# A change to a kernel

A Trainium2 kernel in raw Bass. Each change is traced through the code before it is run; then its result is given, and at the end why.

## The inputs

From the reference program:

~~~python
D_MODEL = 1024
BATCH = 1
SEQ = 256
DEPTH = 1
CHUNK = 64
Q_BLOCK = 128
A_HEADS = 8
A_HEAD_DIM = D_MODEL // 16
A_WIDTH = A_HEADS * A_HEAD_DIM
POOL_WINDOWS = (2, 4, 8, 16)
POOL_GROUPS = len(POOL_WINDOWS)
POOL_WIDTH = D_MODEL // 4
POOL_GROUP_DIM = POOL_WIDTH // POOL_GROUPS
CONV_WIDTH = D_MODEL // 4
CONV_K = 3
N_BRANCH = 3
MIX_WIDTH = A_WIDTH + POOL_WIDTH + CONV_WIDTH
D_FF = 4 * D_MODEL
RMS_EPS = 1e-6
NEG_INF = -1e30
IN_COLS = 3 * A_WIDTH + A_HEADS + POOL_WIDTH + 3 * CONV_WIDTH + N_BRANCH * D_MODEL
MIX_WIDTH_2 = D_MODEL
HEAD_DIM = 64
A_WIDTH_2 = D_MODEL // 4
B_WIDTH = D_MODEL // 2
C_WIDTH = D_MODEL // 4
A_HEADS_2 = A_WIDTH_2 // HEAD_DIM
B_HEADS = B_WIDTH // HEAD_DIM
C_GROUPS = C_WIDTH // HEAD_DIM
IN_COLS_2 = 2 * A_WIDTH_2 + 3 * B_WIDTH + 2 * C_WIDTH
CHUNK_2 = 128
MOBA_BLOCK = 256
MOBA_TOPK = 3
Q_BLK = 64
CONV_WIDTH_2 = 31
MEM_LEN = 256
X_HEADS = 4
X_HEAD_DIM = D_MODEL // X_HEADS
D_FF_2 = 4 * D_MODEL
EPS = 1e-6
def setup_inputs(seed=0):
    out = dict(first_inputs(seed))
    for name, value in second_inputs(seed + 1).items():
        if name != "x":
            out[name + "_2"] = value
    return out
def setup_inputs(seed=0):
    import zlib
    import numpy as np
    out = dict(_drawn_inputs(seed))
    spreads = {}
    factors = {'g_mix_post': 2.904,
     'g_ff_pre': 2.889,
     'g_ff_post': 3.222,
     'b_f': 64.0,
     'pool_scale': 2.904,
     'gate_ln_g_2': 14.076,
     'gate_ln_b_2': 35.165,
     'b_s_2': 25.903,
     'b_dw_2': 3.026,
     'conv_gn_b_2': 20.365,
     'conv_gn_g_2': 4.137,
     'post_ffn_g_2': 2.732}
    for name, (base, spread) in spreads.items():
        noise = np.random.default_rng([zlib.crc32(name.encode()), seed]).standard_normal(out[name].shape)
        drawn = base * np.exp(spread * noise) if base else spread * noise
        out[name] = __import__('jax').numpy.asarray(drawn.astype(out[name].dtype))
    for name, factor in factors.items():
        out[name] = (out[name] * factor).astype(out[name].dtype)
    return out
~~~

## The kernel

This version passes the check below. Parts that the changes do not touch are left out, as marked.

~~~python
from contextlib import ExitStack, contextmanager
import numpy as np
import concourse.bass as bass
import concourse.mybir as mybir
from concourse.alu_op_type import AluOpType as ALU
F32 = mybir.dt.float32
F32R = mybir.dt.float32r
ACT = mybir.ActivationFunctionType
AX = mybir.AxisListType
P = 128
D = 1024
S = 256
NT = S // P
KD = D // P
UK = 2
UN = 512
RING = 4
NEG = -1e30
EPS = 1e-6
NH, DH = 8, 64
XH, XD = 4, 256
WINDOWS = (2, 4, 8, 16)
TAPS3, TAPS31 = 3, 31
# ... lines 24 to 27 left out
COL_AT = dict(zip([n for n, _ in COLUMNS], np.cumsum([0] + [k for _, k in COLUMNS]).tolist()))
N_COLS = sum(k for _, k in COLUMNS)
G_MEM, G_MIX, B_ADA, G_FF, G_MIX2, G_X2, G_FF2 = (COL_AT[n] for n in (
    "mem_g_2", "g_mix_pre", "b_ada", "g_ff_pre", "pre_mix_g_2", "pre_x_g_2", "pre_ffn_g_2"))
W_DW, W_CONV, C_POOL, C_BDW, C_GNG, C_GNB = (COL_AT[n] for n in (
    "w_dw_2", "conv_w", "pool_scale", "b_dw_2", "conv_gn_g_2", "conv_gn_b_2"))
class Counter:
    def __init__(self, sem):
        self.sem, self.n, self.turn, self.per = sem, 0, None, 0
    def value(self):
        return self.n if self.turn is None else self.turn * self.per + self.n
def done(instruction, counter):
    instruction.then_inc(counter.sem, 1)
    counter.n += 1
    return (counter, counter.value())
def wait(engine, *marks):
    for counter, value in marks:
        engine.wait_ge(counter.sem, value)
@contextmanager
def loop(nc, turns, rates):
    starts = {c: c.n for c in rates}
    with nc.Fori(0, turns) as turn:
        for c, per in rates.items():
            c.turn, c.per = turn, per
        yield turn
        for c, per in rates.items():
            assert c.n - starts[c] == per, (c.n - starts[c], per)
    for c, per in rates.items():
        c.turn, c.n = None, starts[c] + per * turns
def as_f32(ap):
    return ap.bitcast(F32)
# ... lines 59 to 61 left out
def emit(nc, t, out, ctx):
# ... lines 63 to 73 left out
    h_f32 = sb("h_f32", [KD, S])
    h_hi = sb("h_hi", [KD, S], F32R)
    h_lo = sb("h_lo", [KD, S], F32R)
    br_hi = sb("branch_hi", [KD, S], F32R)
    br_lo = sb("branch_lo", [KD, S], F32R)
    mem_k = sb("mem_k", [KD, S])
    mem_v = sb("mem_v", [NT, D])
    gates = sb("gates", [3 * KD, S])
# ... lines 82 to 84 left out
    mix = sb("mix", [KD, S])
    soft = sb("softmax", [2, 384])
# ... lines 87 to 89 left out
    pad_u = sb("pad_u", [2, 30 + S])
    win_a = gates[:, 12:14].rearrange("p a s -> p (a s)")
    win_b = gates[:, 14:16].rearrange("p a s -> p (a s)")
    ident = sb("ident", [P])
# ... lines 94 to 98 left out
    cols = sb("vector_columns", [N_COLS])
    half = sb("minus_half", [2])
    adacol = sb("ada_cols", [32])
    silu_c = sb("silu_c", [KD])
    stat = sb("stat", [32])
# ... lines 104 to 118 left out
    bank = [ctx.enter_context(nc.psum_tensor(f"bank{b}", [P, UN], F32)) for b in range(8)]
# ... lines 120 to 123 left out
    used = ctx.enter_context(nc.semaphore("used"))
    ada_used = ctx.enter_context(nc.semaphore("ada_used"))
    PE, AC, VE, PO = counter("pe_done"), counter("act_done"), counter("dve_done"), counter("pool_done")
    def arrivals(name):
        c = counter(name)
        def start(engine, dst, src):
            engine.dma_start(dst, src).then_inc(c.sem, 16)
# ... lines 131 to 133 left out
    def AV(ins):
        return done(ins, VE)
    def AA(ins):
        return done(ins, AC)
    def then_v(ins):
        m = done(ins, VE)
        wait(dve, m)
        return m
# ... lines 142 to 156 left out
    def load_slabs(u0, slabs, w, c0=0, ada0=None):
# ... lines 158 to 170 left out
    def load_pairs(u0, pairs, w, ada0, c0=0):
# ... lines 172 to 208 left out
    FF_STEPS = 8
# ... lines 210 to 220 left out
    for c0 in (2048, 512, 1024, 0, 1536):
# ... lines 222 to 228 left out
    def then_p(ins):
        m = done(ins, PO)
        wait(pool, m)
        return m
# ... lines 233 to 238 left out
    def ada_op():
# ... lines 240 to 242 left out
        unit, k = a * RING + kc // UK, kc % UK
        acc = ada_acc[:, a % 4, :]
        if k == 0:
            dve.wait_ge(ada_in[unit % 2], 16 * (unit // 2 + 1))
        w = ada_raw[:, unit % 2, k, :]
        if kc == 0:
            if ada_sum["free"][a % 4]:
                wait(dve, ada_sum["free"][a % 4])
            ins = dve.tensor_scalar(acc, w, silu_c[:, 0:1], None, ALU.mult)
        else:
            wait(dve, ada_sum["last"])
            ins = dve.scalar_tensor_tensor(out=acc, in0=w, scalar=silu_c[:, kc:kc + 1], in1=acc,
                                           op0=ALU.mult, op1=ALU.add)
        ada_sum["last"] = AV(ins)
        if k == UK - 1:
            wait(dve, ada_sum["last"])
# ... lines 259 to 263 left out
    def split(u, slot):
        first = isinstance(u, int) and u < RING
        act.wait_ge(raw_in[slot], (u - slot) * (16 // RING) + 16)
        if not first:
            act.wait_ge(used, u - (RING - 1))
        act.copy(hi[:, slot], raw[:, slot]).then_inc(hi_done, 1)
        dve.wait_ge(hi_done, u + 1)
        dve.tensor_tensor(lo[:, slot], raw[:, slot], as_f32(hi[:, slot]), ALU.subtract).then_inc(lo_done, 1)
    def split_next():
        if split_at[0] < UNITS:
            split(split_at[0], split_at[0] % RING)
            n = split_at[0] // RING
# ... lines 276 to 284 stand in the diff
            wait(pe, *bank_free[b])
            bank_free[b] = []
    def three_passes(out_ap, a_hi, a_lo, b_hi, b_lo, start, stop, skip=False):
        pe.matmul(out_ap, a_hi, b_hi, start=start, stop=False, skip_group_check=skip)
        pe.matmul(out_ap, a_hi, b_lo, start=False, stop=False, skip_group_check=skip)
        return pe.matmul(out_ap, a_lo, b_hi, start=False, stop=stop, skip_group_check=skip)
    def unit_tokens(slot, k0, in_hi, in_lo, outs, first, last, cols=slice(0, UN), start_first=True):
        for k in range(UK):
            for tt in range(NT):
                tok = slice(tt * P, tt * P + P)
                mm = three_passes(outs[tt], in_hi[:, k0 + k, tok], in_lo[:, k0 + k, tok], hi[:, slot, k, cols],
                                  lo[:, slot, k, cols], first and k == 0 and (start_first or tt == 0),
                                  last and k == UK - 1, skip=True)
        return mm
    def unit_features(slot, k0, in_hi, in_lo, banks, first, last, tiles=4):
        for k in range(UK):
            for f in range(tiles):
                o = banks[f // 2][:, (f % 2) * S:(f % 2) * S + S]
                fc = slice(f * P, f * P + P)
                mm = three_passes(o, hi[:, slot, k, fc], lo[:, slot, k, fc], in_hi[:, k0 + k, :], in_lo[:, k0 + k, :],
# ... lines 305 to 320 left out
    def slab(kind, in_hi, in_lo, between=None, before=None, finish=None):
        b0 = 2 * parity[0]
        parity[0] ^= 1
        claim(b0, b0 + 1)
        for j in range(RING):
            if before:
                before(j)
            result = next_unit(kind, UK * j, in_hi, in_lo, [bank[b0], bank[b0 + 1]] if kind is unit_features
                      else [bank[b0][:, :], bank[b0 + 1][:, :]], first=(j == 0), last=(j == RING - 1),
                      finish=(lambda ps: finish(b0, ps)) if j == RING - 1 else None)
            if between:
                between(j)
        return result
    wait(act, cols_in)
    silu_ok = AA(act.activation(silu_c[:, :], cols[:, 0:KD], ACT.Silu))
    def rstd_of(sumsq, tmp, out_ap, n, ready):
        wait(pool, *ready)
        then_p(pool.tensor_scalar(tmp, sumsq, 1.0 / n, EPS, ALU.mult, ALU.add))
        return then_p(pool.tensor_tensor(out_ap, tmp, half[:, 0:out_ap.shape[1]], ALU.pow))
    NORM = gates[:, 0:8].rearrange("p a s -> p (a s)").rearrange("p (a d) -> p a d", a=NT)
    JUNK = gates[:, 20:24].rearrange("p a s -> p (a s)")
    def pre_norm(src, ready):
        normed = []
        for tt in range(NT):
            wait(act, *ready[tt])
            sq = AA(act.activation(JUNK, src[:, tt, :], ACT.Square, accum_out=stat[:, tt:tt + 1]))
            wait(act, sq)
            rs = rstd_of(stat[:, tt:tt + 1], stat[:, 2 + tt:3 + tt], stat[:, 4 + tt:5 + tt], D, [sq])
            wait(dve, *ready[tt], rs)
            normed.append(AV(dve.tensor_scalar(NORM[:, tt, :], src[:, tt, :], stat[:, 4 + tt:5 + tt], None, ALU.mult)))
# ... lines 351 to 368 stand in the diff
            for k in (2 * b, 2 * b + 1):
                m = AV(dve.scalar_tensor_tensor(out=dst_lo[:, k, :], in0=chunk_ps(k), scalar=gain[:, k:k + 1],
                                                in1=as_f32(dst_hi[:, k, :]), op0=ALU.mult, op1=ALU.subtract))
# ... lines 372 to 382 stand in the diff
            else:
                f32.append(AV(dve.tensor_scalar(h_f32[:, k, :], chunk_ps(k), gain[:, k:k + 1], shift[:, k:k + 1],
                                                ALU.mult, ALU.add)))
            bank_free[4 + k // 2] = [f32[k]]
        marks = [split_act(slice(k, k + 2), f32[k + 1]) for k in range(0, KD, 2)]
        return lambda k: marks[k // 2]
    def split_act(ks, ready, src=None, dst_hi=None, dst_lo=None):
        src = h_f32 if src is None else src
        dst_hi = h_hi if dst_hi is None else dst_hi
        dst_lo = h_lo if dst_lo is None else dst_lo
# ... lines 393 to 405 stand in the diff
        return buf[:, k:k + 2].rearrange("p a s -> p (a s)")
    wait(act, cols_in)
    wait(dve, cols_in)
    wait(pe, ident_ok)
    turned = turn(pre_norm(mem, mem_in))
    wait(dve, silu_ok)
    split_next()
    m_ready = gain_and_split(turned, cols[:, G_MEM:G_MEM + KD], br_hi, br_lo)
    for _ in range(RING - 1):
        split_next()
    then_p(pool.memset(ones[:, :], 1.0))
# ... lines 417 to 436 left out
    for g, w in enumerate(WINDOWS):
        s = 64 * (g % 2)
        then_p(pool.memset(rcount[s:s + 64, g // 2, 16:S], 1.0 / w))
        then_p(pool.tensor_scalar(cnt16[s:s + 64, g // 2, :], cnt16[s:s + 64, 2, :], float(w), None, ALU.min))
    pool_consts = then_p(pool.memset(pad_u[:, :, :], 0.0))
    wait(pool, small_in)
    wsT_ok = then_p(pool.affine_select(out=ws_T[:, :, :], in_=ws_T[:, :, :], compare_op=ALU.is_ge, fill=0.0, base=0,
                                       pattern=[[0, 4], [1, P]], channel_multiplier=-1))
    def wait_chunks(ready_of):
        return lambda j: wait(pe, ready_of(UK * j))
# ... lines 447 to 453 stand in the diff
            x_turned = turn(x_normed)
    wait(dve, pool_consts)
    rcount_ok = AV(dve.reciprocal(rcount[:, :, 0:16], cnt16[:, 0:2, :]))
    def ada_columns(slot, n_slabs, b, c0):
        for s in range(n_slabs):
            for j in range(4):
                mm = pe.matmul(bank[b][:, c0 + 4 * s + j:c0 + 4 * s + j + 1], ada_acc[:, slot + s, j * P:j * P + P],
                               ones[:, 0:1], start=True, stop=True, skip_group_check=True)
        return done(mm, PE)
    def load_row(dst, name, c0=0, group=None):
        return (group or arrivals(name + "_row_in"))(act, dst, t[name][0:1, c0:c0 + D].broadcast_to([P, D]))
    def ada_row(slot, dst, gain_in, b0):
        claim(b0, b0 + 1)
        for s in range(2):
            mm = pe.matmul(bank[b0 + s][:, :], ones[:, :], ada_acc[:, slot + s, :], start=True, stop=True)
        ps = done(mm, PE)
        wait(dve, ps, gain_in)
        for s in range(2):
            cs = slice(s * UN, s * UN + UN)
            added = AV(dve.tensor_tensor(dst[:, cs], dst[:, cs], bank[b0 + s][:, :], ALU.add))
            wait(dve, added)
            bank_free[b0 + s] = [added]
# ... lines 476 to 482 stand in the diff
        assert ada_sum["slab"] == 4
        wait(pe, ada_sum["ready"][3])
        b = 2 * parity[0]
        claim(b)
# ... lines 487 to 489 left out
        m = then_v(dve.tensor_tensor(adacol[:, 0:16], bank[b][:, 0:16], cols[:, B_ADA:B_ADA + 16], ALU.add))
        bank_free[b] = [m]
        m = then_v(dve.scalar_tensor_tensor(out=adacol[:, 8:16], in0=adacol[:, 8:16], scalar=1.0,
                                            in1=cols[:, G_MIX:G_MIX + KD], op0=ALU.add, op1=ALU.mult))
        wait(act, m)
# ... lines 495 to 501 stand in the diff
    k_ok = slab(unit_features, h_hi, h_lo,
         finish=evac_to(lambda i: pair(kT, 2 * i)))
    claim(4)
    wait(pe, small_in)
    for tt in range(NT):
        for k in range(KD):
            mm = pe.matmul(bank[4][:, tt * NH:tt * NH + NH], h_f32[:, k, tt * P:tt * P + P], w_fl[:, k, :],
                           start=(k == 0), stop=(k == KD - 1))
    fl_ps = done(mm, PE)
    wait(dve, fl_ps, small_in)
    for tt in range(NT):
# ... lines 513 to 526 left out
    v_ok = slab(unit_tokens, h_hi, h_lo,
         finish=evac_to(lambda i: v_tok[:, i, :]))
# ... lines 529 to 538 left out
    class HeadPair:
# ... lines 540 to 548 left out
        def scores(self, first_waits):
            g, soft = self.g, self.soft
            claim(*self.logit_banks)
            wait(pe, *first_waits)
            for e, tt, c0, c1 in self.parts():
                rows_ = slice(64 * e, 64 * e + 64)
                b = bank[self.logit_banks[e]]
                mm = pe.matmul(b[:, c0:c1], qT[rows_, g, tt * P:tt * P + P], kT[rows_, g, 0:c1 - c0],
                               start=True, stop=not self.forget)
                if self.forget:
                    head = 2 * g + e
                    mm = pe.matmul(b[:, c0:c1], nlogf8[:, 0, head:head + 1].to_broadcast([P, P]),
                                   upper[:, 0:c1 - c0], start=False, stop=(tt == 0))
                    if tt == 1:
                        mm = pe.matmul(b[:, c0 + P:c1], nlogf8[:, 1, head:head + 1].to_broadcast([P, P]),
                                       upper[:, 0:P], start=False, stop=True)
            ps = done(mm, PE)
            wait(dve, ps)
            for e, tt, c0, c1 in self.parts():
                dst, src_ps = soft[:, e, c0:c1], bank[self.logit_banks[e]][:, c0:c1]
                keys = slice(P, S) if tt == 0 else slice(0, S)
                if self.forget:
                    m = AV(dve.scalar_tensor_tensor(out=dst, in0=src_ps, scalar=cum8[:, tt, 2 * g + e:2 * g + e + 1],
                                                    in1=mask[:, keys], op0=ALU.add, op1=ALU.add))
                else:
                    slope = 2.0 ** (-8.0 * (2 * g + e + 1) / NH)
                    m = AV(dve.scalar_tensor_tensor(out=dst, in0=dist[:, keys], scalar=8.0 * slope, in1=src_ps,
                                                    op0=ALU.mult, op1=ALU.add))
                bank_free[self.logit_banks[e]] = [m]
            wait(dve, m)
            for e, tt, c0, c1 in self.parts():
# ... lines 580 to 590 stand in the diff
            wait(dve, self.exp_ok)
            m = AV(dve.reciprocal(self.rsum, self.rsum))
            wait(act, m)
            for e, tt, c0, c1 in self.parts():
                i = 2 * e + tt
                m = AA(act.activation(self.soft[:, e, c0:c1], self.soft[:, e, c0:c1], ACT.Copy,
                                      scale=self.rsum[:, i:i + 1]))
            self.prob_ok = m
        def turn(self):
            claim(*self.banks)
            wait(pe, self.prob_ok)
            for e in range(2):
                for c in range(0, 3 * P, P):
                    mm = pe.transpose(bank[self.banks[e]][:, c:c + P], self.soft[:, e, c:c + P], ident[:, :])
            ps = done(mm, PE)
            wait(act, ps)
            m0 = AA(act.copy(self.turned[:, 0, :], bank[self.banks[0]][:, 0:384]))
            wait(dve, ps)
            m1 = AV(dve.tensor_copy(self.turned[:, 1, :], bank[self.banks[1]][:, 0:384]))
            bank_free[self.banks[1]] = [m1]
            self.turned_ok = [m0, m1]
        def attend(self, v_ready):
            wait(pe, *self.turned_ok, *v_ready)
            for e in range(2):
                vc = slice((2 * self.g + e) * DH, (2 * self.g + e) * DH + DH)
                o = bank[self.banks[0]][64 * e:64 * e + 64]
                pT = self.turned[:, e, :]
                pe.matmul(o[:, 0:P], v_tok[:, 0, vc], pT[:, 0:P], start=True, stop=True)
                pe.matmul(o[:, P:S], v_tok[:, 0, vc], pT[:, P:S], start=True, stop=False)
                mm = pe.matmul(o[:, P:S], v_tok[:, 1, vc], pT[:, S:S + P], start=False, stop=True)
            self.branch_ok = to_branch(self.banks[0], slice(0, S), self.g, done(mm, PE))
    def to_branch(b, cols, tile, ps, scale=None, n=1):
# ... lines 623 to 645 left out
    pairs1 = [HeadPair(g, soft, probT_pair, True, (4, 5), (6, 7)) for g in range(4)]
    att1_waits = [*q_ok, *k_ok, cum_ok, upper_ok, mask_ok]
# ... lines 648 to 651 left out
    row_in = load_row(rowtmp[:, :], "g_mix_post", 0, mix_rows)
    gate_rows = []
    def make_gate_m_row(j):
        if j == 1:
            assert ada_sum["slab"] >= 6
# ... lines 657 to 664 stand in the diff
    PADW = 16
    for tile in range(2):
        then_p(pool.memset(win_a[:, 0:PADW], 0.0))
        then_p(pool.memset(win_b[:, 0:PADW], 0.0))
        then_p(pool.tensor_copy(pad_u[:, tile, PADW:PADW + S], mix[:, tile, :]))
        src = pad_u[:, tile, 0:PADW + S]
        bufs = (win_a, win_b)
        for step in range(2 * tile + 2):
            shift = 2 ** step
            last_step = step == 2 * tile + 1
            rows_ = slice(64, P) if last_step else slice(0, P)
            dst = bufs[step % 2]
# ... lines 677 to 686 left out
    wait(pool, *mixB_ok)
    conv_y = gates[:, 16:18]
    for tile in range(2):
        tap = gates[:, 12 + tile, :]
# ... lines 691 to 693 left out
        for k in range(TAPS3):
            wcol = cols[:, W_CONV + 2 * k + tile:W_CONV + 2 * k + tile + 1].to_broadcast([P, S])
            then_p(pool.tensor_tensor(tap if k else conv_y[:, tile, :], pad_u[:, tile, k:k + S], wcol, ALU.mult))
            if k:
                then_p(pool.tensor_tensor(conv_y[:, tile, :], conv_y[:, tile, :], tap, ALU.add))
        conv_ok = then_p(pool.tensor_tensor(conv_y[:, tile, :], conv_y[:, tile, :], mix[:, 4 + tile, :], ALU.mult))
    def gate_tiles(s):
        def take(b0, ps):
            wait(act, ps)
            if s == 3:
                wait(act, conv_br)
            for i in range(2):
                m = AA(act.activation(pair(gates, 4 * s + 2 * i), bank[b0 + i][:, :], ACT.Sigmoid))
# ... lines 707 to 724 stand in the diff
            claim(b)
            wait(pe, ada_sum["ready"][7])
            ps = ada_columns(2, 2, b, 0)
            ada_sum["free"][2:4] = [ps] * 2
            wait(dve, ps)
            m = AV(dve.tensor_tensor(adacol[:, 16:24], bank[b][:, 0:8], cols[:, B_ADA + 24:B_ADA + 32], ALU.add))
            bank_free[b] = [m]
        if s == 2:
            claim(7)
            wait(pe, pool_in, wpool_in, wp_zero)
            for tile in range(2):
                mm = pe.matmul(bank[7][:, tile * S:tile * S + S], wpool[:, tile, :], pooled[:, tile, :],
                               start=True, stop=True)
            ps = done(mm, PE)
            for tile in range(2):
                pool_ok = to_branch(7, slice(tile * S, tile * S + S), 4 + tile, ps,
                                    scale=cols[:, C_POOL + tile:C_POOL + tile + 1])
                wait(act, pool_ok)
            conv_br = split_to_branch(conv_y, 6, 2, conv_ok)
        if s == 3:
            wait(act, row0_ok)
            ff_rows = arrivals("ff_rows_in")
            load_row(rows[:, 1, :], "b_ada", 5 * D, ff_rows)
            row1_in = load_row(rowtmp[:, :], "g_ff_post", 0, ff_rows)
# ... lines 749 to 755 stand in the diff
                wait(pe, *([pr.branch_ok for pr in pairs1] if br == 0 else [pool_ok] if br == 1 else [conv_br]))
            for j in units:
                next_unit(unit_features, UK * j, br_hi, br_lo, [bank[b] for b in banks], first=(j == units[0]),
                          last=(j == units[-1]))
            ps = used_up_to(at[0])
            wait(dve, ps, gates_ok)
            for i, b in enumerate(banks):
                g = pair(gates, KD * br + 4 * n + 2 * i)
                if br == 0:
                    m = AV(dve.tensor_tensor(pair(h_f32, 4 * n + 2 * i), g, bank[b][:, :], ALU.mult))
                else:
                    m = AV(dve.tensor_tensor(g, g, bank[b][:, :], ALU.mult))
                bank_free[b] = [m]
# ... lines 769 to 780 stand in the diff
    wait(pe, ada_sum["ready"][9])
    ps = ada_columns(0, 2, 4, 0)
    wait(dve, ps)
    m = then_v(dve.tensor_tensor(adacol[:, 24:32], bank[4][:, 0:8], cols[:, B_ADA + 32:B_ADA + 40], ALU.add))
    bank_free[4] = [m]
    ffcols = then_v(dve.scalar_tensor_tensor(out=adacol[:, 24:32], in0=adacol[:, 24:32], scalar=1.0,
                                             in1=cols[:, G_FF:G_FF + KD], op0=ALU.add, op1=ALU.mult))
    def post_half(n, banks, ps, row, row_ok):
        wait(act, ps)
        wait(dve, row_ok)
        for tt in range(NT):
# ... lines 792 to 808 left out
    def out_projection(in_hi, in_lo, row, row_ok, before=None):
        for n in range(2):
            half_done = slab(unit_tokens, in_hi, in_lo, before=before if n == 0 else None,
                             finish=lambda b0, ps: post_half(n, (b0, b0 + 1), ps, row, row_ok))
        return post_sum(*half_done)
    x_ok = out_projection(h_hi, h_lo, rows[:, 0, :], row0_ok, before=lambda j: wait(pe, merged_ok[j]))
    def feed_forward(name, ready_of, row, row_ok):
        made = counter(name + "_made")
        first_used = at[0]
        hid = h_f32[:, 0:4]
        split_f = counter(name + "_relu")
        def w1_slab(u, before=None):
            for q in range(RING):
# ... lines 822 to 824 left out
                unit_features(q, UK * q, h_hi, h_lo, [bank[0], bank[1]], first=(q == 0),
                              last=(q == RING - 1)).then_inc(used, 1)
                split_ahead(u + q, q)
        def split_ahead(u, slot):
            if isinstance(u, int) and u + RING >= UNITS:
                return
            split(u + RING, slot)
            if isinstance(u, int):
                split_at[0] = u + RING + 1
        def take_hidden(j, u_end):
            act.wait_ge(used, u_end)
            if not (isinstance(j, int) and j == 0):
                act.wait_ge(made.sem, j)
            for i in range(2):
                act.activation(pair(hid, 2 * i), bank[i][:, :], ACT.Relu).then_inc(split_f.sem, 1)
            for i in range(2):
                dve.wait_ge(split_f.sem, j * 2 + (i + 1))
# ... lines 842 to 867 stand in the diff
        w1_slab(u, before=lambda q: wait(pe, ready_of(UK * q)))
# ... lines 869 to 892 stand in the diff
        return post_sum(*half_done[1])
    VE_PER_STEP = 6
    wait(act, ffcols)
    h_ready = affine_and_split(turn(pre_norm(x, x_ok)), adacol[:, 24:32], adacol[:, 16:24])
    row_post_mix = load_row(rows[:, 0, :], "post_mix_g_2")
    assert ada_sum["slab"] == A_SLABS
    wait(pe, ada_sum["ready"][A_SLABS - 1])
    _, row1_ok = ada_row(2, rows[:, 1, :], row1_in, 2)
# ... lines 901 to 905 left out
    def take_glu(b0, ps):
        sig = gates[:, 16:18]
        wait(act, ps)
        sig_ok = AA(act.activation(pair(gates, 16), bank[b0 + 1][:, :], ACT.Sigmoid))
        bank_free[b0 + 1] = [sig_ok]
        wait(dve, sig_ok, pad_zero)
        for tile in range(2):
            m = AV(dve.tensor_tensor(pad_u[:, tile, TAPS31 - 1:], bank[b0][:, tile * S:tile * S + S],
                                     sig[:, tile, :], ALU.mult))
        bank_free[b0] = [m]
        return m
# ... lines 917 to 922 stand in the diff
        def emit_tap():
            wait(dve, tap_marks[-1])
            if k == 0:
                ins = dve.tensor_scalar(conv_y[:, 0, :], pad_u[:, 0, 0:S], tap_column(0, 0), cols[:, C_BDW:C_BDW + 1],
                                        ALU.mult, ALU.add)
            else:
                ins = dve.scalar_tensor_tensor(out=conv_y[:, 0, :], in0=pad_u[:, 0, k:k + S], scalar=tap_column(k, 0),
                                               in1=conv_y[:, 0, :], op0=ALU.mult, op1=ALU.add)
            tap_marks.append(AV(ins))
        return emit_tap
# ... lines 933 to 943 stand in the diff
    wait(dve, dist_ok)
    def floats(a, b):
        return gates[:, a:b].rearrange("p a s -> p (a s)").rearrange("p (e c) -> p e c", e=2)
    pairs2 = [HeadPair(g, floats(3 * g, 3 * g + 3), probT_pair if g % 2 == 0 else floats(12, 15), False,
# ... lines 948 to 954 stand in the diff
        v_gelu = AA(act.activation(pair(mix, 2), bank[b0 + 1][:, :], ACT.Gelu))
        bank_free[b0], bank_free[b0 + 1] = [u_ok], [v_gelu]
        return u_ok, v_gelu
    def gate_norm():
        wait(dve, late["gelu"][1], small_in)
        for tt in range(NT):
# ... lines 961 to 972 stand in the diff
            then_v(dve.tensor_tensor(vg[:, tt, :], vg[:, tt, :], ln_rows[:, 0, :], ALU.mult))
            late["v"] = then_v(dve.tensor_tensor(vg[:, tt, :], vg[:, tt, :], ln_rows[:, 1, :], ALU.add))
    def gate_mix():
        b = 2 * parity[0]
        claim(b)
        wait(pe, late["v"], wsT_ok)
        for h in range(4):
            for tt in range(NT):
                c0 = (h // 2) * S + tt * P
                mm = pe.matmul(bank[b][64 * (h % 2):64 * (h % 2) + 64, c0:c0 + P], vg[:, tt, h * 64:h * 64 + 64],
                               ws_T[:, h, :], start=True, stop=True)
        ps = done(mm, PE)
        wait(dve, ps, late["gelu"][0])
        for tile in range(2):
            for tt in range(NT):
                c = slice(tt * P, tt * P + P)
                m = AV(dve.tensor_tensor(ya[:, tile, c], bank[b][:, tile * S + tt * P:tile * S + tt * P + P],
                                         bs_row[:, tile, :], ALU.add))
        bank_free[b] = [m]
        wait(dve, m)
        m = then_v(dve.tensor_tensor(ya, ya, u_T, ALU.mult))
        late["ya"] = split_to_branch(ya, 4, 2, m)
# ... lines 995 to 1001 stand in the diff
        wait(dve, ps, tap_marks[-1], conv1_ok)
        cen = then_v(dve.tensor_tensor(conv2, conv2, bank[NORM_BANK][:, :], ALU.subtract))
        wait(act, cen)
        late["squares"] = AA(act.activation(sq2, conv2, ACT.Square))
    def conv_norm():
        wait(pe, late["squares"])
        ps = done(pe.matmul(bank[NORM_BANK][:, :], blockmean[:, :], sq2, start=True, stop=True), PE)
# ... lines 1009 to 1018 stand in the diff
            m = AA(act.activation(conv_y[:, tile, :], conv_y[:, tile, :], ACT.Silu,
                                  bias=cols[:, C_GNB + tile:C_GNB + tile + 1],
                                  scale=cols[:, C_GNG + tile:C_GNG + tile + 1]))
        late["yc"] = split_to_branch(conv_y, 6, 2, m)
    p0, p1, p2, p3 = pairs2
    def start_pair(pr):
# ... lines 1025 to 1034 stand in the diff
    b0 = 2 * parity[0]
    parity[0] ^= 1
    claim(b0, b0 + 1)
    def unit_mixed(slot, k0, first, last):
        unit_features(slot, k0, h_hi, h_lo, [bank[b0]], first, last, tiles=2)
        return unit_tokens(slot, k0, h_hi, h_lo, [bank[b0 + 1][:, 0:S], bank[b0 + 1][:, S:2 * S]], first, last,
                           cols=slice(S, 2 * S), start_first=False)
    for j in range(RING):
        late["gelu"] = next_unit(unit_mixed, UK * j, first=(j == 0), last=(j == RING - 1),
                                 finish=(lambda ps: take_gelu(b0, ps)) if j == RING - 1 else None)
        follow(j)
    v_ok = slab(unit_tokens, h_hi, h_lo, between=lambda j: follow(RING + j), finish=evac_to(lambda i: v_tok[:, i, :]))
    tiles_of = {0: 4, 1: 0, 2: 2, 3: 6}
    claim(0, 1, 2, 3)
    for i, (n, k) in enumerate(OUT2_ORDER):
        if k == 0:
            wait(pe, late["ya"])
        elif k == 3:
            wait(pe, late["yc"])
        else:
            wait(pe, pairs2[2 * k - 2].branch_ok, pairs2[2 * k - 1].branch_ok)
        half_done = next_unit(unit_tokens, tiles_of[k], br_hi, br_lo, [bank[2 * n][:, :], bank[2 * n + 1][:, :]],
                              first=(k == 0), last=(k == 3), finish=(lambda ps: post_half(
# ... lines 1058 to 1065 left out
    mx, negmx, rsum = att[:, 0:2], att[:, 2:4], att[:, 4:6]
# ... lines 1067 to 1070 left out
        for tt in range(NT):
# ... lines 1072 to 1076 left out
        for tt in range(NT):
# ... lines 1078 to 1081 left out
        pr = xprob[h % 2]
        for tt in range(NT):
# ... lines 1084 to 1088 left out
        for tt in range(NT):
# ... lines 1090 to 1092 left out
        pr = xprob[h % 2]
# ... lines 1094 to 1112 left out
    xq_ok = [slab(unit_features, h_hi, h_lo, before=wait_chunks(h_ready), finish=evac_to(lambda i: pair(xq, 2 * i)))]
# ... lines 1114 to 1121 left out
    xq_ok.append(slab(unit_features, h_hi, h_lo, between=between, finish=evac_to(lambda i: pair(xq, 4 + 2 * i))))
# ... lines 1123 to 1127 left out
    x_ok = out_projection(br_hi, br_lo, rows[:, 1, :], row_post_x, before=lambda j: wait(pe, xp[f"o{j}"]))
# ... lines 1129 to 1131 left out
    for tt in range(NT):
# ... lines 1133 to 1160 left out
~~~

## The check

Each version is built for the chip and then run in the instruction-level simulator with its race detector on. The run must end, and the outputs must be finite and agree with the reference within bounds. A version can fail by a data race, a semaphore race, a deadlock, NaN or inf, wrong values, a read of memory that it has not written, or a refusal by the build. The simulator fills memory that was never written with NaN and refuses most reads of bytes that still belong to an earlier tile.

## Change 1, to the kernel above

~~~diff
--- before.py
+++ after.py
@@ -276,9 +276,10 @@
             for _ in range(2 if n < 4 or n in (5, 6) else 0 if n == 4 else 1):
                 ada_op()
             split_at[0] += 1
-            for _ in range(min(len(background), 3)):
-                background.pop(0)()
-    background = []
+            for queue, n in ((background, 3), (pool_background, 2)):
+                for _ in range(min(len(queue), n)):
+                    queue.pop(0)()
+    background, pool_background = [], []
     bank_free = [[] for _ in range(8)]
     def claim(*banks):
         for b in banks:
@@ -351,18 +352,21 @@
         return normed
     def turn(normed):
         claim(4, 5, 6, 7)
+        turned = []
         for tt in range(NT):
             wait(pe, normed[tt])
             for k in range(KD):
                 c0 = (k % 2) * S + tt * P
-                turned = pe.transpose(bank[4 + k // 2][:, c0:c0 + P], NORM[:, tt, k * P:k * P + P], ident[:, :])
-        return done(turned, PE)
+                mm = pe.transpose(bank[4 + k // 2][:, c0:c0 + P], NORM[:, tt, k * P:k * P + P], ident[:, :])
+                if tt == NT - 1 and k % 2:
+                    turned.append(done(mm, PE))
+        return turned
     def chunk_ps(k):
         return bank[4 + k // 2][:, (k % 2) * S:(k % 2) * S + S]
     def gain_and_split(turned, gain, dst_hi, dst_lo):
         marks = []
-        wait(act, turned)
         for b in range(KD // 2):
+            wait(act, turned[b])
             for k in (2 * b, 2 * b + 1):
                 m = AA(act.activation(dst_hi[:, k, :], chunk_ps(k), ACT.Copy, scale=gain[:, k:k + 1]))
             wait(dve, m)
@@ -372,11 +376,10 @@
             bank_free[4 + b] = [m]
             marks.append(m)
         return lambda k: marks[k // 2]
-    def affine_and_split(turned, gain, shift, hi_free=()):
-        wait(act, turned)
-        wait(dve, turned)
+    def affine_and_split(turned, gain, shift):
         f32 = []
         for k in range(KD):
+            wait(act if (k // 2) % 2 == 0 else dve, turned[k // 2])
             if (k // 2) % 2 == 0:
                 f32.append(AA(act.activation(h_f32[:, k, :], chunk_ps(k), ACT.Identity, bias=shift[:, k:k + 1],
                                              scale=gain[:, k:k + 1])))
@@ -393,13 +396,16 @@
         wait(dve, ready)
         then_v(dve.tensor_copy(dst_hi[:, ks, :], src[:, ks, :]))
         return AV(dve.tensor_tensor(dst_lo[:, ks, :], src[:, ks, :], as_f32(dst_hi[:, ks, :]), ALU.subtract))
-    def evac_to(dst):
-        return lambda b0, ready: evac_copy(b0, ready, dst)
-    def evac_copy(b0, ready, dst):
+    def evac_to(dst, scalar_only=False):
+        return lambda b0, ready: evac_copy(b0, ready, dst, scalar_only)
+    def evac_copy(b0, ready, dst, scalar_only=False):
         wait(act, ready)
         m0 = AA(act.copy(dst(0), bank[b0][:, :]))
-        wait(dve, ready)
-        m1 = AV(dve.tensor_copy(dst(1), bank[b0 + 1][:, :]))
+        if scalar_only:
+            m1 = AA(act.copy(dst(1), bank[b0 + 1][:, :]))
+        else:
+            wait(dve, ready)
+            m1 = AV(dve.tensor_copy(dst(1), bank[b0 + 1][:, :]))
         bank_free[b0], bank_free[b0 + 1] = [m0], [m1]
         return [m0, m1]
     def pair(buf, k):
@@ -447,7 +453,7 @@
     x_normed = None
     for n in range(2):
         slab(unit_features, br_hi, br_lo, before=wait_chunks(m_ready) if n == 0 else None,
-             finish=evac_to(lambda i: pair(mem_k, 4 * n + 2 * i)))
+             finish=evac_to(lambda i: pair(mem_k, 4 * n + 2 * i), scalar_only=True))
         if n == 0:
             x_normed = pre_norm(x, [[x_in], [x_in]])
         else:
@@ -476,7 +482,7 @@
             m = AV(dve.tensor_tensor(dst[:, cs], dst[:, cs], rowtmp[:, cs], ALU.mult))
         return ps, m
     slab(unit_tokens, br_hi, br_lo,
-         finish=evac_to(lambda i: mem_v[:, i, 0:UN]))
+         finish=evac_to(lambda i: mem_v[:, i, 0:UN], scalar_only=True))
     def mixer_columns(j):
         if j != 1:
             return
@@ -495,7 +501,7 @@
         mixer_input.append(affine_and_split(x_turned, adacol[:, 8:16], adacol[:, 0:8]))
     mixer_input = []
     slab(unit_tokens, br_hi, br_lo, between=mixer_columns,
-         finish=evac_to(lambda i: mem_v[:, i, UN:2 * UN]))
+         finish=evac_to(lambda i: mem_v[:, i, UN:2 * UN], scalar_only=True))
     h_ready = mixer_input[0]
     q_ok = slab(unit_features, h_hi, h_lo, before=wait_chunks(h_ready),
          finish=evac_to(lambda i: pair(qT, 2 * i)))
@@ -580,11 +586,12 @@
                 i = 2 * e + tt
                 m = AV(dve.tensor_reduce(self.mx[:, i:i + 1], soft[:, e, c0:c1], AX.X, ALU.max))
             wait(dve, m)
-            m = AV(dve.tensor_scalar(self.negmx, self.mx, -0.125, None, ALU.mult))
-            wait(act, m)
+            self.max_ok = AV(dve.tensor_scalar(self.negmx, self.mx, -0.125, None, ALU.mult))
+        def exponentials(self):
+            wait(act, self.max_ok)
             for e, tt, c0, c1 in self.parts():
                 i = 2 * e + tt
-                m = AA(act.activation(soft[:, e, c0:c1], soft[:, e, c0:c1], ACT.Exp, bias=self.negmx[:, i:i + 1],
+                m = AA(act.activation(self.soft[:, e, c0:c1], self.soft[:, e, c0:c1], ACT.Exp, bias=self.negmx[:, i:i + 1],
                                       scale=0.125, accum_out=self.rsum[:, i:i + 1]))
             self.exp_ok = m
         def normalize(self):
@@ -657,8 +664,23 @@
             wait(pe, ada_sum["ready"][5])
             gate_rows.append(ada_row(0, gate_m_row, row_in, 2 * parity[0]))
             ada_sum["free"][0:2] = [gate_rows[0][0]] * 2
+    def attention1(unit):
+        g, stage = unit // 6, unit % 6
+        if g >= 4:
+            return
+        pr = pairs1[g]
+        if stage == 0:
+            pr.scores(att1_waits)
+        if stage == 1:
+            pr.exponentials()
+        if stage == 2:
+            pr.normalize()
+        if stage == 4:
+            pr.turn()
+        if stage == 5:
+            pr.attend(v_ok)
     mixA_ok = slab(unit_features, h_hi, h_lo, between=make_gate_m_row, finish=evac_to(lambda i: pair(mix, 2 * i)))
-    mixB_ok = slab(unit_features, h_hi, h_lo, finish=evac_to(lambda i: pair(mix, 4 + 2 * i)))
+    mixB_ok = slab(unit_features, h_hi, h_lo, between=attention1, finish=evac_to(lambda i: pair(mix, 4 + 2 * i)))
     _, row0_ok = gate_rows[0]
     wait(pool, *mixA_ok, rcount_ok)
     pooled = gates[:, 18:20]
@@ -707,18 +729,8 @@
                 bank_free[b0 + i] = [m]
             return m
         return take
-    def attention1(unit):
-        pr, stage = pairs1[unit // 6], unit % 6
-        if stage == 0:
-            pr.scores(att1_waits)
-        if stage == 2:
-            pr.normalize()
-        if stage == 3:
-            pr.turn()
-        if stage == 4:
-            pr.attend(v_ok)
     for s in range(6):
-        gates_ok = slab(unit_features, h_hi, h_lo, between=lambda j: attention1(4 * s + j), finish=gate_tiles(s))
+        gates_ok = slab(unit_features, h_hi, h_lo, between=lambda j: attention1(RING + 4 * s + j), finish=gate_tiles(s))
         if s == 1:
             assert ada_sum["slab"] >= 8
             b = 2 * parity[0]
@@ -749,7 +761,7 @@
     merged_ok = []
     for n in range(2):
         sets = ((0, 1), (2, 3), (4, 5)) if n == 0 else ((6, 7), (0, 1), (2, 3))
-        got = []
+        got, added = [], [None, None]
         for br, (units, banks) in enumerate(zip(((0, 1), (2,), (3,)), sets)):
             claim(*banks)
             if n == 0:
@@ -769,12 +781,16 @@
                 got.append(m)
             if br:
                 for i in range(2):
-                    wait(dve, got[-1])
+                    wait(pool, got[len(got) - 2 + i])
                     acc = pair(h_f32, 4 * n + 2 * i)
-                    m = AV(dve.tensor_tensor(acc, acc, pair(gates, KD * br + 4 * n + 2 * i), ALU.add))
-                    got.append(m)
+                    added[i] = then_p(pool.tensor_tensor(acc, acc, pair(gates, KD * br + 4 * n + 2 * i), ALU.add))
         for i in range(2):
-            merged_ok.append(split_act(slice(4 * n + 2 * i, 4 * n + 2 * i + 2), got[-1]))
+            k = 4 * n + 2 * i
+            wait(act, added[i])
+            m = AA(act.copy(pair(h_hi, k), pair(h_f32, k)))
+            wait(dve, m)
+            merged_ok.append(AV(dve.tensor_tensor(pair(h_lo, k), pair(h_f32, k), as_f32(pair(h_hi, k)),
+                                                  ALU.subtract)))
     parity[0] = 0
     assert ada_sum["slab"] >= 10
     claim(4)
@@ -842,26 +858,27 @@
                 r = pair(hid, 2 * i)
                 m = AV(dve.tensor_tensor(r, r, r, ALU.mult))
             wait(dve, m)
-        def split_hidden(w2_end):
+        def split_hidden(w2_end, tile0=0):
             for i in range(2):
                 f = slice(2 * i, 2 * i + 2)
+                to = slice(tile0 + 2 * i, tile0 + 2 * i + 2)
                 if i == 0 and w2_end is not None:
                     dve.wait_ge(used, w2_end)
-                then_v(dve.tensor_copy(br_hi[:, f, :], hid[:, f, :]))
-                ins = dve.tensor_tensor(br_lo[:, f, :], hid[:, f, :], as_f32(br_hi[:, f, :]), ALU.subtract)
+                then_v(dve.tensor_copy(br_hi[:, to, :], hid[:, f, :]))
+                ins = dve.tensor_tensor(br_lo[:, to, :], hid[:, f, :], as_f32(br_hi[:, to, :]), ALU.subtract)
                 m = AV(ins)
             wait(dve, m)
             dve.sem_inc(made.sem, 1)
-        def w2_step(j, u, first, last, after=None):
+        def w2_step(j, u, first, last, after=None, tile0=0):
             pe.wait_ge(made.sem, j + 1)
             for q in range(RING):
                 pe.wait_ge(lo_done, u + (q + 1))
                 n = q // 2
-                unit_tokens(q, UK * (q % 2), br_hi, br_lo, [bank[4 + 2 * n][:, :], bank[5 + 2 * n][:, :]],
+                unit_tokens(q, tile0 + UK * (q % 2), br_hi, br_lo, [bank[4 + 2 * n][:, :], bank[5 + 2 * n][:, :]],
                             first=first and q % 2 == 0, last=last and q % 2 == 1).then_inc(used, 1)
-                split_ahead(u + q, q)
                 if after:
                     after(q)
+                split_ahead(u + q, q)
         u = at[0]
         assert u % RING == 0
         claim(0, 1, 4, 5, 6, 7)
@@ -869,24 +886,30 @@
         take_hidden(0, u + RING)
         split_hidden(None)
         u += RING
-        def step(i, u, first):
+        LAST_TILE = 4
+        def step(i, u, first, final=False):
             pe.wait_ge(split_f.sem, i * 2 + 2)
             w1_slab(u)
             take_hidden(i + 1, u + RING)
-            w2_step(i, u + RING, first, False)
-            split_hidden(u + 2 * RING)
+            if not final:
+                w2_step(i, u + RING, first, False)
+            split_hidden(None if final else u + 2 * RING, tile0=LAST_TILE if final else 0)
+            if final:
+                w2_step(i, u + RING, first, False)
         step(0, u, True)
         u += 2 * RING
-        with loop(nc, FF_STEPS - 2, {VE: VE_PER_STEP}) as i:
+        with loop(nc, FF_STEPS - 3, {VE: VE_PER_STEP}) as i:
             step(i + 1, i * (2 * RING) + u, False)
-        u += (FF_STEPS - 2) * 2 * RING
+        u += (FF_STEPS - 3) * 2 * RING
+        step(FF_STEPS - 2, u, False, final=True)
+        u += 2 * RING
         split_at[0] = u + RING
         half_done = []
         def after(q):
             if q % 2:
                 n = q // 2
                 half_done.append(post_half(n, (4 + 2 * n, 5 + 2 * n), used_up_to(u + q + 1), row, row_ok))
-        w2_step(FF_STEPS - 1, u, False, True, after)
+        w2_step(FF_STEPS - 1, u, False, True, after, tile0=LAST_TILE)
         at[0] = u + RING
         bank_free[0] = bank_free[1] = [(split_f, 2 * FF_STEPS)]
         parity[0] = 0
@@ -917,6 +940,7 @@
     glu_ok = slab(unit_features, h_hi, h_lo, before=wait_chunks(h_ready), finish=take_glu)
     conv_y = mix[:, 4:6]
     tap_marks = [glu_ok]
+    late = {}
     def tap_column(k, tile):
         return cols[:, W_DW + 2 * k + tile:W_DW + 2 * k + tile + 1]
     def vector_tap(k):
@@ -933,11 +957,14 @@
     background.extend(vector_tap(k) for k in range(TAPS31))
     wait(pool, glu_ok)
     tap = gates[:, 15, :]
-    for k in range(TAPS31):
-        dst = tap if k else conv_y[:, 1, :]
-        then_p(pool.tensor_tensor(dst, pad_u[:, 1, k:k + S], tap_column(k, 1).to_broadcast([P, S]), ALU.mult))
-        other = tap if k else cols[:, C_BDW + 1:C_BDW + 2].to_broadcast([P, S])
-        conv1_ok = then_p(pool.tensor_tensor(conv_y[:, 1, :], conv_y[:, 1, :], other, ALU.add))
+    def pool_tap(k):
+        def emit_tap():
+            dst = tap if k else conv_y[:, 1, :]
+            then_p(pool.tensor_tensor(dst, pad_u[:, 1, k:k + S], tap_column(k, 1).to_broadcast([P, S]), ALU.mult))
+            other = tap if k else cols[:, C_BDW + 1:C_BDW + 2].to_broadcast([P, S])
+            late["conv1"] = then_p(pool.tensor_tensor(conv_y[:, 1, :], conv_y[:, 1, :], other, ALU.add))
+        return emit_tap
+    pool_background.extend(pool_tap(k) for k in range(TAPS31))
     q_ok = slab(unit_features, h_hi, h_lo, finish=evac_to(lambda i: pair(qT, 2 * i)))
     k_ok = slab(unit_features, h_hi, h_lo, finish=evac_to(lambda i: pair(kT, 2 * i)))
     att2_waits = [*q_ok, *k_ok]
@@ -948,7 +975,6 @@
                        *[(4, 5) if g % 2 == 0 else (6, 7)] * 2) for g in range(4)]
     ya = gates[:, 18:20]
     u_T, vg = mix[:, 0:2], mix[:, 2:4]
-    late = {}
     def take_gelu(b0, ps):
         wait(act, ps)
         u_ok = AA(act.activation(pair(mix, 0), bank[b0][:, :], ACT.Gelu))
@@ -961,12 +987,9 @@
             then_v(dve.bn_stats(stats6[:, tt, :], vg[:, tt, :]))
             m = then_v(dve.bn_aggr(stat[:, 2 * tt:2 * tt + 2], stats6[:, tt, :]))
         var = stat[:, 0:4].rearrange("p (a b) -> p a b", b=2)[:, :, 1]
-        late["var"] = AV(dve.tensor_scalar(stat[:, 4:6], var, EPS, None, ALU.add))
-        wait(act, late["var"])
-        late["std"] = AA(act.activation(stat[:, 6:8], stat[:, 4:6], ACT.Sqrt))
+        late["rstd"] = rstd_of(var, stat[:, 4:6], stat[:, 6:8], 1, [m])
     def gate_scale():
-        wait(dve, late["std"])
-        then_v(dve.reciprocal(stat[:, 6:8], stat[:, 6:8]))
+        wait(dve, late["rstd"])
         for tt in range(NT):
             then_v(dve.tensor_scalar(vg[:, tt, :], vg[:, tt, :], stat[:, 2 * tt:2 * tt + 1], stat[:, 6 + tt:7 + tt],
                                      ALU.subtract, ALU.mult))
@@ -995,7 +1018,8 @@
     conv2, sq2 = pair(mix, 4), pair(mix, 6)
     NORM_BANK = 4
     def conv_center():
-        assert not background
+        assert not background and not pool_background
+        conv1_ok = late["conv1"]
         claim(NORM_BANK)
         wait(pe, tap_marks[-1], conv1_ok, pool_consts)
         ps = done(pe.matmul(bank[NORM_BANK][:, :], blockmean[:, :], conv2, start=True, stop=True), PE)
@@ -1009,10 +1033,9 @@
         wait(dve, ps)
         m = AV(dve.tensor_scalar(sq2, bank[NORM_BANK][:, :], EPS, None, ALU.add))
         bank_free[NORM_BANK] = [m]
-        wait(act, m)
-        m = AA(act.activation(sq2, sq2, ACT.Sqrt))
+        wait(pool, m)
+        m = then_p(pool.tensor_tensor(sq2, sq2, half[:, 0:1].to_broadcast([P, 2 * S]), ALU.pow))
         wait(dve, m)
-        then_v(dve.reciprocal(sq2, sq2))
         m = then_v(dve.tensor_tensor(conv2, conv2, sq2, ALU.mult))
         wait(act, m)
         for tile in range(2):
@@ -1025,10 +1048,11 @@
         return lambda: pr.scores(att2_waits)
     def finish_pair(pr):
         return lambda: pr.attend(v_ok)
-    plan = {0: [start_pair(p0)], 1: [start_pair(p1)], 2: [p0.normalize], 3: [gate_norm, start_pair(p2), p1.normalize],
-            4: [gate_scale], 5: [start_pair(p3), gate_mix, p2.normalize], 6: [p0.turn], 7: [p1.turn, p3.normalize],
-            8: [finish_pair(p0), finish_pair(p1)], 9: [p2.turn, p3.turn], 10: [finish_pair(p2), finish_pair(p3)],
-            12: [conv_center], 13: [conv_norm]}
+    plan = {0: [start_pair(p0)], 1: [p0.exponentials, start_pair(p1)], 2: [p1.exponentials, p0.normalize],
+            3: [gate_norm, start_pair(p2), p1.normalize],
+            4: [p2.exponentials, gate_scale], 5: [start_pair(p3), p2.normalize], 6: [p3.exponentials, gate_mix, p0.turn],
+            7: [p1.turn, p3.normalize], 8: [finish_pair(p0), finish_pair(p1)], 9: [p2.turn, p3.turn],
+            10: [finish_pair(p2), finish_pair(p3)], 11: [conv_center], 12: [conv_norm]}
     def follow(unit):
         for step in plan.get(unit, ()):
             step()
~~~

### Trace

1. Hunks in order.
- `split_next`: a second queue `pool_background`, two pops per call.
- `turn`: returns four PE marks, one per bank 4..7. `gain_and_split` and `affine_and_split` wait per bank.
- `evac_to(..., scalar_only)`: ACT evacuates both banks for mem_k and mem_v.
- `HeadPair`: exponentials split from `scores`.
- `attention1`: starts in the mixB slab, stages 0,1,2,4,5, with offset RING in the gate slabs.
- Merge: adds move to Pool, the hi copy to ACT.
- `feed_forward`: loop of 5 turns, step 6 peeled, last hidden in tiles 4..7, `after` before `split_ahead`.
- Second layer: deferred Pool taps, `rstd_of` for the gate norm, Pool pow in `conv_norm`, new `plan`.

2. `split_next` now reuses the name `n`. The ada count `range(2 if n < 4 ...)` is evaluated before the new loop, and nothing after it in the function reads `n`. Both queues exist before the first printed call.

3. `turn`: with tt=1, k=1,3,5,7 `done` is attached. Is bank 4 complete at k=1? Its tt=0 blocks and its k=0 block are earlier matmuls, and the Trainium skill's TensorE page says matmuls complete in program order. ACT then reads bank 4 while PE writes bank 5, a different bank. In `gain_and_split` DVE reads after `wait(dve, m)`, where m is an ACT copy behind `wait(act, turned[b])`. In `affine_and_split` ACT takes banks 4 and 6, DVE takes 5 and 7, each with its own mark. NORM is rewritten by DVE, which has waited for `turned[3]` directly or through ACT.

4. `scalar_only`: both copies follow `wait(act, ready)`, and both bank_free entries become ACT marks. DVE loses a wait here; could its next NORM write for x overtake the mem transposes? `gain_and_split` already put DVE behind an ACT mark after `turned[3]`, so no.

5. Exponentials: `max_ok` is the DVE mark of negmx, and ACT waits for it before reading soft and negmx. For pairs1, the next pair's scores overwrite soft. That DVE write waits for the new ps, issued on PE after the earlier pair's transposes. negmx is reused only after `normalize` made DVE wait for `exp_ok`. For pairs2, the printed schedule keeps the same distance: p0.normalize at 2 precedes p2.scores at 3, and p1.normalize at 3 precedes p3.scores at 5.

6. `attention1` by numbers: mixB gives units 0..3, gate slab s gives 4+4s..7+4s, up to 27. Four pairs take units 0..23; g=4 returns. Turns fall at 4, 10, 16, 22 and attends one unit later. Between turn and attend bank 6 has no fresh bank_free entry; does anything claim 6 or 7 there? The s==2 block claims bank 7 after unit 15, when pair 2 has only normalized; its turn at 16 then claims 6 and 7, including the mark from `to_branch`. The s==1 block runs after unit 11 (attend of pair 1) and takes bank 0 or 2. Slabs use banks 0..3, scores use 4 and 5. `att1_waits` and v_ok are set before mixB. Pair 3 attends at 23, before the merge needs `branch_ok`.

7. Merge, n=0: br=0 gives got[0..1]; br=1 appends two, so `got[len(got)-2+i]` is got[2] and got[3]; br=2 gives got[4], got[5]. Waiting for a later DVE mark covers the h_f32 product of br=0. The Pool adds have `then_p` waits between them. ACT waits for added[i], copies to the F32R h_hi as `split` does to `hi`, and DVE subtracts after m. Does PE still read h_hi? Its gate slabs precede the branch matmuls whose ps DVE waited for, and Pool and ACT follow DVE. Later writes into gates by DVE or ACT follow the last added mark. merged_ok has four entries for j=0..3.

8. feed_forward counts. Step 0, loop i=0..4 for steps 1..5, peeled step 6, last w2_step 7: eight w2 steps. VE per loop turn: 2 squares + 4 in split_hidden = 6. Peeled step: PE waits split_f>=14; w1; ACT waits made>=7 before overwriting hid; DVE writes tiles 4..7 and made becomes 8. Then w2_step(6) waits made>=7 and reads tiles 0..3. Are tiles 0..3 intact? Only 4..7 were written, so dropping `wait_ge(used, ...)` is sound; earlier readers of 4..7 belong to stages finished before the norm. w2_step(7) waits made>=8 and reads k0=4 and 6. Deadlock question: the weights of w2_step(6) are split during the w1 slab, each waiting for used values already emitted, and split_hidden waits for no w2 unit. Splitting reaches u+3 relative to the new u, matching `split_at[0] = u + RING`.

9. In the last w2_step, post_half precedes split_ahead. post_half after q=1 waits for unit u+1, and PE for u+2 needs lo_done u+3, split earlier. No cycle appears.

10. Pool taps: 31 taps at 2 per call need 16 calls; q, k, mixed and v slabs give 16 (32 slots), before `conv_center` at 11. The vector queue needs 11 calls. `late` is moved ahead of the closures, and `conv1_ok` is read from it inside `conv_center`. The tap buffer gates[15] is outside floats(0..12), floats(12,15), sig 16:18 and ya 18:20. conv_y tile 1 is mix[5], untouched by gelu (mix 0..3). pad_u is behind `wait(pool, glu_ok)`.

11. `rstd_of(var, stat[4:6], stat[6:8], 1, [m])`: var is [P,2] with stride 2, half has 2 columns, so shapes agree. Pool waits for bn_aggr, DVE waits for rstd before `gate_scale`. In `conv_norm` Pool raises [P,512] to half broadcast; DVE added EPS first, so the base is positive, and no PSUM operand reaches Pool. The removed reciprocals match the power -0.5.

12. `plan`: exponentials come between scores and normalize for all four pairs. gate_mix at 6 stays inside the v slab (units 4..7), so its bank is still the idle pair, and late["ya"] exists before the output units. conv_center at 11 claims bank 4 after p2's attend at 10; conv_norm at 12 only supplies late["yc"] earlier.

13. Forecast: the riskiest new access is the write of br tiles 4..7 in the peeled step while PE still has w2_step(6) to run; it is closed by the disjoint `tile0` and by `pe.wait_ge(made.sem, j + 1)`. The left-out allocations, HeadPair fields and branch helper leave some doubt. The printed lines point to a pass.

Verdict before the run: it passes the check (chance of passing: 83 in 100).

### Result

The version passed the check.

## Why change 1 passed

A near version failed with a data race:

~~~text
RaceCondition: Single-core race (core 0)
READ(softmax) without proper synchronization with prior op WRITE(softmax) which is Activation instruction #311, but this READ is only synchronized with Activation instructions through #310.
Prior Instruction I-5763 : ACT Activation wait:S[dve_done]>=339 out=[dt.float32@softmax_set:[[768, 128], [1, 128]], dt.float32@softmax_stats_set+8:[[48, 128], [1, 1]]] in=[dt.float32@softmax_set:[[768, 128], [1, 128]], dt.float32@softmax_stats_set+4:[[48, 128], [1, 1]], 0.125, 0] func=ActivationFunctionType.Exp  update:S[act_done]++1
[cut]
~~~

From that version to this one:

~~~diff
--- before.py
+++ after.py
@@ -592,5 +592,5 @@
             for e, tt, c0, c1 in self.parts():
                 i = 2 * e + tt
-                m = AA(act.activation(soft[:, e, c0:c1], soft[:, e, c0:c1], ACT.Exp, bias=self.negmx[:, i:i + 1],
+                m = AA(act.activation(self.soft[:, e, c0:c1], self.soft[:, e, c0:c1], ACT.Exp, bias=self.negmx[:, i:i + 1],
                                       scale=0.125, accum_out=self.rsum[:, i:i + 1]))
             self.exp_ok = m
~~~

The split of `scores` is where it could most easily have broken. `g, soft = self.g, self.soft` stays in `scores`. In the new `exponentials`, a bare `soft` would resolve to the enclosing `soft = sb("softmax", [2, 384])`.

The four `pairs1` pass that same buffer, so the name makes no difference there. The `pairs2` pass `floats(3 * g, 3 * g + 3)`, a separate region of `gates` for each pair. The line `self.soft[:, e, c0:c1]` keeps each in-place Exp on its own logits.

The near version has the bare name. Its message shows an Exp that reads and writes `softmax`, followed by a READ(softmax) synchronized only through Activation #310, while the write is #311. The reader is cut. It is likely the first Exp of p1: the plan puts `p1.exponentials` before `p0.normalize`, and DVE first waits for p0's `exp_ok` in that `normalize`. So p1's `max_ok` cannot carry p0's Exp. The +8 and +4 stats offsets fit pair 0, slice 0.

Besides racing, the near version would have normalized raw logits in layer two (not run). The deciding rule, Python name scope, comes from the code. That same-engine reuse on ACT needs a wait or an explicit drain follows from the message only if the cut reader is that Exp.

On a chip. No chip run of this version is shown, and a pass in the simulator leaves that open.

The trace in hindsight. The forecast was right. Step 5 came nearest to deciding it, with `max_ok` and the order of scores, exponentials and normalize, but it wrote only "reading soft and negmx" and never asked which buffer the name means outside `scores`. For `pairs2` it leaned on the earlier schedule ("keeps the same distance") rather than on the separate `floats` regions. Steps 8 and 10 recount correctly: 5 loop turns, 6 VE marks per turn, 16 calls for 31 Pool taps and 11 for the vector taps. Step 10 counts one `split_next` per unit, which rests on the left-out body of `next_unit`; step 6 rests on the left-out end of `to_branch`. The pass settles both doubts for the simulator, along with the allocations named in step 13.

To carry over. When a method nested in a larger function is split, check each bare local name in the new half: it may silently bind to an outer buffer that matches for one set of objects and not for another.
